# Conditioned two-layer trunk: Fourier mixing, retention, gated feed-forward, final norm

A Trainium2 kernel in Tile, and a series of changes to it. Each change is traced through the code, then its result is given.

`trunk` loads weights through the sync queue into `raw`, splits them on ScalarE and VectorE into `high` and `low`, and multiplies the parts on TensorE into eight `ps` banks. `run` walks `program` and splits weights up to `LOOK = 4` steps past the entry it has reached, `issue` loads `LOADS = 4` pieces further, and Tile's slots and dependencies order the rest. A `Unit` forms its result from seven products, "1", "2", "6", "7", "5", "3" and "4"; `Quarters.half` writes their operands into tags `a0` to `a13`, one slot each, "1" and "2" from token half 0, and "7", "6" and "5" once token half 1 is there. `first_units` starts three units around the work on token half 1, and no other printed line adds `last_sums`, so retention's head 0 also comes through it. There u0 and u1 are the "v" and "qk" units, because `gated` has room for one quarter in `r["early"]` and `first_units` runs products "2" and "5" of both.

## The inputs

The reference program's inputs, by name, type and shape:

~~~text
x: float32 [1, 512, 1024]
c: float32 [1, 1024]
w_ada: float32 [2, 1024, 6144]
b_ada: float32 [2, 6144]
norm_mix_g: float32 [2, 1024]
norm_ffn_g: float32 [2, 1024]
w_fourier_out: float32 [1, 1024, 1024]
w_ret_in: float32 [1, 1024, 6144]
w_ret_out: float32 [1, 2048, 1024]
w_ffn_in: float32 [2, 1024, 5632]
w_ffn_out: float32 [2, 2816, 1024]
final_norm_g: float32 [1024]
w_ada_final: float32 [1024, 2048]
b_ada_final: float32 [2048]
~~~

## The kernel

This version passes the check below. Parts that the changes do not touch are left out, as marked.

~~~python
import math
import numpy as np
import concourse.bass as bass
import concourse.tile as tile
from concourse import mybir
from concourse._compat import with_exitstack
from concourse.masks import make_identity
F32 = mybir.dt.float32
F32R = mybir.dt.float32r
I32 = mybir.dt.int32
AF = mybir.ActivationFunctionType
ALU = mybir.AluOpType
P = 128
D = 1024
S = 512
DEPTH = 2
H = 4
DK = 256
DV = 512
FF = 2816
EPS = 1e-6
NT = S // P
ND = D // P
UNITS = FF // 256
SCALES = [(0, 1), (0, 4), (1, 1), (1, 4), (2, 1)]
VECTORS = SCALES + [(i, ch) for i in range(DEPTH) for ch in (0, 2, 3, 5)] + [(2, 0)]
FFN_SUPER = [(0, 3), (3, 2), (5, 2), (7, 2), (9, 2)]
FFN_AFTER = {3: [0], 5: [1], 7: [2], 10: [3, 4]}
MASK_W = 896
LOOK = 4
LOADS = 4
SUMS = 2
URGENT = 500
def _plan():
    plan = {}
    def put(name, w, layer, k0, nk, c0, nc):
        plan[name] = (w, layer, k0, nk, c0, nc)
# ... lines 38 to 103 left out
    def rows(x):
        return x.reshape(-1, P, x.shape[1]).transpose(1, 0, 2).reshape(P, -1)
# ... lines 106 to 111 left out
class InOrder:
    def __init__(self, tc, *engines):
        self.tc, self.before = tc, dict.fromkeys(engines)
    def __enter__(self):
        self.known = len(self.tc.nc.cur_bb.bb.instructions)
    def __exit__(self, *_):
        order = mybir.DependencyInfo(mybir.DependencyClass.NoSync, mybir.DependencyReason.DATA)
        for i in self.tc.nc.cur_bb.bb.instructions[self.known :]:
            if i.engine in self.before:
                last = self.before[i.engine]
                if last is not None:
                    self.tc.add_manual_dep(i, last, order, reason="in order")
                self.before[i.engine] = i.name
@with_exitstack
def trunk(ctx, tc, A, where, out):
    nc = tc.nc
    pool = lambda name, bufs, **kw: ctx.enter_context(tc.tile_pool(name=name, bufs=bufs, **kw))
    const = pool("const", 1)
    xpool = pool("x", 1)
    hpool = pool("h", 1)
    raws = pool("raw", 8)
    comb = pool("comb", 1)
    highs = pool("high", 5)
    lows = pool("low", 5)
    big = pool("big", 8)
    tmp = pool("tmp", 8)
    small = pool("small", 2)
    psum = pool("psum", 8, space=bass.MemoryType.PSUM)
    RS = -8192.0
    def ps():
        return psum.tile([P, 512], F32, name="ps")
    def t2k():
        return tmp.tile([P, 512], F32, name="t2k")
    def t4k(dtype=F32):
        return big.tile([P, D], dtype, name="t4k")
    def held(tag, dtype=F32R):
        return hpool.tile([P, D], dtype, name=tag)
    def tok(m):
        return slice(m * P, (m + 1) * P)
    def half(n):
        return slice(n * 512, (n + 1) * 512)
    def f32(ap):
        return ap.bitcast(F32)
    def k2(t):
        return t.rearrange("p (k c) -> p k c", k=2)
    def k4(t):
        return t.rearrange("p (k c) -> p k c", k=4)
    def split(dst_h, dst_l, src):
        nc.scalar.copy(out=dst_h, in_=src)
        nc.vector.tensor_tensor(out=dst_l, in0=src, in1=f32(dst_h), op=ALU.subtract)
    def mm3(o, a, b, first, last, **kw):
        (ah, al), (bh, bl) = a, b
        nc.tensor.matmul(o, ah, bh, start=first, stop=False, **kw)
        nc.tensor.matmul(o, ah, bl, start=False, stop=False, **kw)
        nc.tensor.matmul(o, al, bh, start=False, stop=last, **kw)
    def rsqrt_steps(columns, ys):
        ys += [small.tile([P, 1], F32, name=f"rs_y{n}") for n in range(len(columns))]
        us = [small.tile([P, 1], F32, name=f"rs_u{n}") for n in range(len(columns))]
        every = list(zip(columns, ys, us))
        for m, y, u in every:
            nc.vector.tensor_scalar(
# ... lines 173 to 187 left out
        assert s == RS
    def rsqrt_of(columns):
        ys = []
        for _ in rsqrt_steps(columns, ys):
            pass
        return ys
    def guarded(v, scale):
        m = small.tile([P, 1], F32, name="rs_m")
        nc.vector.tensor_scalar(out=m, in0=v, scalar1=scale, scalar2=EPS, op0=ALU.mult, op1=ALU.add)
        return m
    c_act = const.tile([P, D], F32, name="c_act")
    vectors = const.tile([P, 20 * ND], F32, name="vectors")
    c_cols, gains, bias = vectors[:, 0:ND], vectors[:, ND : 6 * ND], vectors[:, 6 * ND :]
    scratch = pool("scratch", 1, space=bass.MemoryType.DRAM)
    def spot(n, dtype=F32):
        return xpool.tile([P, D], dtype, name=f"x{n}")
    x = [spot(n) for n in range(4)]
    def xt(j):
        return x[j // 2][:, half(j % 2)]
    ident = const.tile([P, P], F32, name="ident")
    warm = small.tile([P, 1], F32, name="warm")
    nc.vector.memset(warm, 0.0)
    nc.scalar.activation(out=warm, in_=warm, func=AF.Silu)
    make_identity(nc, ident)
    one = const.tile([1, S // 2], F32R, name="one")
    program = []
    def add(fn, *needs):
        program.append((needs, fn))
    steps, at, fresh = [], {}, []
    state = {"step": 0, "load": 0, "piece": 0}
    loads, ready, mods, opening, wide = {}, {}, {}, set(), set()
    closing, shares = [], {(0, 1): 2, (0, 0): 2, (0, 3): 4, (0, 4): 4}
    def pieces_of(step):
        if step[0] == "ada" or len(step) != 5:
            return [step]
        kind, i, u, tag, _ = step
        if (kind, i, u) in opening:
            ks = {"1": [(0, 0)], "2": [(1, 0)], "7": [(0, 1), (1, 1)]}
        else:
            ks = {"1": [(0, 0)], "2": [(1, 0), (0, 1)], "6": [(1, 1)]}
        return [(kind, i, u, k, s) for k, s in ks.get(tag, [])]
    def issue(upto):
        while state["load"] < min(upto, len(fresh)):
            name = fresh[state["load"]]
            w, n = where[name]
            if name[:3] in wide and name[4] == 1:
                t = t4k()
            elif name[:3] == ("ada", 0, 1) and name[3] >= 4:
                t = highs.tile([P, D], F32, name="high")
            elif name[:3] == ("ada", 0, 0) and name[3] < 4:
                t = lows.tile([P, D], F32, name="low")
            else:
                t = raws.tile([P, D], F32, name="raw")
            state["last"] = nc.sync.dma_start(out=t, in_=A[w][n])
            loads[name] = t
            state["load"] += 1
    def high_low(raw):
        h = highs.tile([P, D], F32R, name="high")
        low = lows.tile([P, D], F32R, name="low")
        split(h, low, raw)
        return h, low
    def use_next():
        step = steps[state["step"]]
        state["step"] += 1
        state["piece"] += len(pieces_of(step))
        issue(state["piece"] + LOADS)
        if step[0] == "ada":
            conditioning(step, loads.pop(step))
        elif len(step) == 5:
            ready[step] = combined(step)
        else:
            h, low = (k2(t) for t in high_low(loads.pop(step)))
            ready[step] = [(h[:, k, :], low[:, k, :]) for k in range(2)]
    def combined(step):
        kind, i, u, tag, _ = step
        r = lambda k, s: loads[kind, i, u, k, s]
        def minus(dst, p, q, eng=nc.vector):
            eng.tensor_tensor(out=dst, in0=p, in1=q, op=ALU.subtract)
        if tag == "1":
            o = high_low(r(0, 0))
        elif tag == "2":
            o = high_low(r(1, 0))
            if (kind, i, u) not in opening:
                minus(r(0, 0), r(0, 1), r(0, 0))
        elif tag == "7":
            if (kind, i, u) in opening:
                minus(r(0, 0), r(0, 1), r(0, 0))
                minus(r(0, 1), r(1, 1), r(0, 1))
            o = high_low(loads.pop((kind, i, u, 0, 1)))
        elif tag == "6":
            t2 = comb.tile([P, D], F32, name="t2")
            minus(t2, r(1, 1), r(0, 0))
            minus(r(1, 0), r(1, 0), t2)
            o = high_low(t2)
            if (kind, i, u) not in opening:
                minus(r(0, 1), r(1, 1), r(0, 1))
        else:
            o = high_low(loads.pop((kind, i, u, *{"5": (0, 0), "3": (1, 1), "4": (1, 0)}[tag])))
        return k4(o[0]), k4(o[1])
    def settle(key, q=ND - 1):
        if key not in shares:
            q = ND - 1
        last = at["ada", *key, q]
        while state["step"] <= last:
            use_next()
        for name, it in closing:
            if name[:2] == key and name[2] <= q:
                for _ in it:
                    pass
    def run():
        for needs, fn in program:
            if needs:
                upto = max(at[n] for n in needs) + 1 + LOOK
                while state["step"] < min(upto, len(steps)):
                    use_next()
            fn(*[ready.pop(n) for n in needs])
    def conditioning(step, t):
        _, i, ch, q = step
        n = i * 6 + ch
        if q == 0:
            mods[i, ch] = const.tile([P, ND], F32, name=f"mod{n}")
        v = mods[i, ch]
        nc.vector.scalar_tensor_tensor(
            out=t, in0=t, scalar=1.0, in1=c_act, op0=ALU.mult, op1=ALU.mult, accum_out=v[:, q : q + 1]
        )
        for _, it in closing:
            next(it, None)
        size = shares.get((i, ch), ND)
        if (q + 1) % size == 0:
            closing.append(((i, ch, q), closed(i, ch, q + 1 - size, q)))
    def closed(i, ch, first, q):
        v = mods[i, ch][:, first : q + 1]
        cols = lambda n: slice(n * ND + first, n * ND + q + 1)
        nc.vector.tensor_tensor(out=v, in0=v, in1=bias[:, cols(VECTORS.index((i, ch)))], op=ALU.add)
        yield
        if (i, ch) in SCALES:
            nc.vector.tensor_tensor(out=v, in0=v, in1=gains[:, cols(SCALES.index((i, ch)))], op=ALU.mult)
    def part(t):
        return slice(t * 256, (t + 1) * 256)
    class Norm:
        def __init__(self, i, sc, sh):
            self.key = (i, sc), (i, sh)
            self.turned, self.mean, self.r = {}, {}, {}
            self.start()
        def sums(self, t, j):
            for c in range(2):
                if j in (0, 4, 7):
                    self.turned[t, c] = ps()
                o = self.turned[t, c]
                nc.tensor.transpose(o[:, tok(j % 4)], xt(j)[:, part(t)][:, tok(c)], ident)
                if j not in (3, 6, 7):
                    continue
                cols = slice(0 if j < 7 else 384, 512 if j != 6 else 384)
                ss = small.tile([P, 1], F32, name=f"ss{c}{j}")
                with tc.high_priority(offset=URGENT):
                    nc.scalar.activation(out=o[:, cols], in_=o[:, cols], func=AF.Square, accum_out=ss)
                    if j == 3:
                        nc.vector.tensor_scalar(out=ss, in0=ss, scalar1=1.0 / D, scalar2=EPS, op0=ALU.mult, op1=ALU.add)
                    else:
                        nc.vector.scalar_tensor_tensor(
                            out=ss, in0=ss, scalar=1.0 / D, in1=self.mean[t, c], op0=ALU.mult, op1=ALU.add
                        )
                self.mean[t, c] = ss
        def rate(self, t):
            o = ps()
            self.r[t] = o[:, 0:256]
            with tc.high_priority(offset=URGENT):
                rs = rsqrt_of([self.mean[t, c] for c in range(2)])
            for c, r in enumerate(rs):
                nc.tensor.transpose(o[:, tok(c)], r.broadcast_to([P, P]), ident)
        def spread(self, t, k):
            for key in self.key:
                settle(key, 4 * k + 3)
            with tc.high_priority(offset=URGENT):
                for _ in self.half(t, k):
                    pass
        def scale(self, t):
            self.rate(t)
            for key in self.key:
                settle(key)
            with tc.high_priority(offset=URGENT), InOrder(tc, mybir.EngineType.Activation):
                first, second = (self.half(t, k) for k in range(2))
                next(first)
                for _ in first:
                    next(second)
                for _ in second:
                    pass
        def modulated(self, t, j, dst, high=None):
            sc, sh = (mods[k][:, j : j + 1] for k in self.key)
            nc.vector.scalar_tensor_tensor(
                out=dst, in0=xt(j)[:, part(t)], scalar=sc, in1=self.r[t], op0=ALU.mult, op1=ALU.mult
            )
            if high is not None:
                nc.scalar.activation(out=high, in_=dst, func=AF.Identity, bias=sh)
            nc.scalar.activation(out=dst, in_=dst, func=AF.Identity, bias=sh)
    class Quarters(Norm):
        TAGS = {"1": 0, "2": 1, "6": 2, "3": 3, "7": 4, "5": 5, "4": 6}
        def start(self):
            self.h, self.l, self.q = {}, {}, {}
        def half(self, t, k):
            q = t4k()
            halves = [half(n) for n in range(2)]
            def held_of(tag):
                n = self.TAGS[tag]
                h, low = held(f"a{n}"), held(f"a{n + 7}")
                self.h[tag], self.l[tag] = k4(h), k4(low)
                return h, low
            def parts(tag, src):
                split(*held_of(tag), src)
            def combine(dst, p, q, op):
                nc.vector.tensor_tensor(out=dst, in0=p, in1=q, op=op)
            self.q[t, k] = q
            h = None
            if t == 0:
                h, low = held_of("12"[k])
            for j in range(4):
                self.modulated(t, 4 * k + j, q[:, part(j)], h and h[:, part(j)])
                if k and j % 2:
                    yield
            if t == 0:
                for c in halves:
                    combine(low[:, c], q[:, c], f32(h[:, c]), ALU.subtract)
            elif k == 0:
                yield
                a11 = self.q[0, 0]
                h, low = held_of("7")
                for c in halves:
                    combine(a11[:, c], a11[:, c], q[:, c], ALU.subtract)
                    nc.scalar.copy(out=h[:, c], in_=a11[:, c])
                    yield
                for c in halves:
                    combine(low[:, c], a11[:, c], f32(h[:, c]), ALU.subtract)
            else:
                a11, a12, a21 = (self.q.pop(n) for n in ((0, 0), (0, 1), (1, 0)))
                h, low = held_of("6")
                for c in halves:
                    combine(a11[:, c], q[:, c], a11[:, c], ALU.subtract)
                    split(h[:, c], low[:, c], a11[:, c])
                combine(a21, a21, q, ALU.add)
                parts("5", a21)
# ... lines 428 to 431 left out
        def op(self, t):
            return self.h[t], self.l[t]
    class Final(Norm):
        def start(self):
            pass
        def half(self, t, k):
            for j in range(4 * k, 4 * k + 4, 2):
                y = t2k()
                for i in range(2):
                    self.modulated(t, j + i, y[:, part(i)])
                nc.sync.dma_start(out=out[j * P : (j + 2) * P, part(t)].rearrange("(k p) t -> p k t", p=P), in_=k2(y))
                yield
    def add_gated(key, j, sl, o):
        nc.vector.scalar_tensor_tensor(
            out=xt(j)[:, sl], in0=o, scalar=mods[key][:, j : j + 1], in1=xt(j)[:, sl], op0=ALU.mult, op1=ALU.add
        )
    def out_product(a, names, key, tail, ns=range(2)):
        last = 2 * len(names[0]) - 1
        for n in ns:
            banks = []
            for i, name in enumerate(names[n]):
                def act(w, n=n, i=i, banks=banks):
                    if i == 0:
                        banks += [ps() for _ in range(4)]
                    if 2 * i + 1 == last:
                        settle(key)
                    for j in range(4):
                        for k, b in enumerate(w):
                            kt = 2 * i + k
                            mm3(banks[j], [t[:, tok(j)] for t in b], a(kt), kt == 0, kt == last)
                        if 2 * i + 1 == last:
                            add_gated(key, 4 * n + j, slice(0, S), banks[j])
                add(act, name)
                if tail:
                    tail.pop(0)()
    def out_product_last(a, names, key, following, ns=range(2)):
        w, squared = {}, []
        def act(t, n, *pieces):
            if t == 0:
                w[n] = [b for piece in pieces for b in piece]
                if n == ns[0]:
                    settle(key)
                    made["norm"] = following()
            nxt = made["norm"]
            if ns[0] == n:
                squared.extend((t, j) for j in range(4 * n))
            for c in range(4):
                j = 4 * n + c
                o = ps()[:, 0:256]
                for k, b in enumerate(w[n]):
                    first, last = k == 0, k == len(w[n]) - 1
                    b, m = [p[:, tok(c)] for p in b], [p[:, part(t)] for p in a(k)]
                    mm3(o, b, m, first, last)
                with tc.high_priority(offset=URGENT):
                    add_gated(key, j, part(t), o)
                squared.append((t, j))
                while len(squared) > SUMS:
                    nxt.sums(*squared.pop(0))
                if (t, j) == (1, 3 if ns[0] == 0 else 6):
                    nxt.rate(0)
                    nxt.spread(0, 0)
                    if ns[0] == 0:
                        nxt.spread(0, 1)
        for t in range(2):
            for n in ns:
                add(lambda *p, t=t, n=n: act(t, n, *p), *(names[n] if t == 0 else ()))
    def last_sums():
        for j in range(ND - SUMS, ND):
            made["norm"].sums(1, j)
    made = {}
    def fourier():
        hs = S // 2
        f = []
        def front():
            tab, xin, cs = [], {}, []
            nc.sync.dma_start(out=vectors, in_=A["vectors"])
            for n in range(2):
                o = ps()
                for j in range(4):
                    nc.tensor.transpose(o[:, tok(j)], c_cols[:, 4 * n + j : 4 * n + j + 1].broadcast_to([P, P]), ident)
                cs.append(o)
            ch = []
            for p in range(2):
                for m in (p, p + 2):
                    xin[m] = t4k()
                    nc.sync.dma_start(out=xin[m], in_=A["x"][tok(m), :])
                t = held(f"a{12 + p}", F32)
                nc.sync.dma_start(out=t[:, 0 : S + 2], in_=A["t_seq"][:, p * (S + 2) : (p + 1) * (S + 2)])
                tab.append(t[:, 0 : S + 2])
                ch.append(t[:, D - 3 * P :])
            issue(8)
            for p in range(2):
                nc.sync.dma_start(out=ch[p], in_=A["t_ch"][:, 3 * p * P : 3 * (p + 1) * P])
            issue(12)
            banks = {}
            def turn(m):
                for k in range(2):
                    o = ps()
                    for j in range(4):
                        nc.tensor.transpose(o[:, tok(j)], xin[m][:, tok(4 * k + j)], ident)
                    for i in range(2):
# ... lines 533 to 535 left out
                        elif m == 2:
                            nc.scalar.copy(out=dst[:, :, hs : hs + 1], in_=src[:, :, 0:1])
                            nc.scalar.copy(out=dst[:, :, S - P + 1 : S], in_=src[:, :, P - 1 : 0 : -1])
                        else:
                            nc.scalar.copy(out=dst[:, :, hs + 1 : hs + 1 + P], in_=src[:, :, ::-1])
            tabs, means, e, o, eh, el, oh, ol = ([] for _ in range(8))
            halves = [half(n) for n in range(2)]
            for p in range(2):
                th, tl = (held(f"a{2 * p + n}")[:, 0 : S + 2] for n in range(2))
                tabs.append((th, tl))
                for n, v in enumerate((eh, el, oh, ol)):
                    v.append(held(f"a{4 + 4 * p + n}"))
                e.append(t4k())
                o.append(t4k())
            def table_low(p):
                nc.vector.tensor_tensor(out=tabs[p][1], in0=tab[p], in1=f32(tabs[p][0]), op=ALU.subtract)
            def squares(p):
                means.append([])
                for m, junk in ((p, el[p]), (p + 2, ol[p])):
                    ss = small.tile([P, 1], F32, name=f"ss{m}")
                    nc.scalar.activation(out=junk, in_=xin[m], func=AF.Square, accum_out=ss)
                    means[p].append(ss)
            def fold(p, c):
                nc.vector.scalar_tensor_tensor(
                    out=e[p][:, c], in0=xin[p][:, c], scalar=rs[0], in1=o[p][:, c], op0=ALU.mult, op1=ALU.add
                )
                nc.scalar.copy(out=eh[p][:, c], in_=e[p][:, c])
                yield
                nc.vector.scalar_tensor_tensor(
                    out=o[p][:, c], in0=xin[p][:, c], scalar=rs[0], in1=o[p][:, c], op0=ALU.mult, op1=ALU.subtract
                )
                nc.scalar.copy(out=oh[p][:, c], in_=o[p][:, c])
                yield
            def scaled(p):
                for c in halves:
                    if p:
                        nc.scalar.mul(out=o[p][:, c], in_=xin[p + 2][:, c], mul=rs[1])
                    else:
                        nc.vector.tensor_scalar(
                            out=o[p][:, c], in0=xin[p + 2][:, c], scalar1=rs[1], scalar2=None, op0=ALU.mult
                        )
            def lows_of(p):
                for c in halves:
                    nc.vector.tensor_tensor(out=el[p][:, c], in0=e[p][:, c], in1=f32(eh[p][:, c]), op=ALU.subtract)
                    nc.vector.tensor_tensor(out=ol[p][:, c], in0=o[p][:, c], in1=f32(oh[p][:, c]), op=ALU.subtract)
                    yield
            with InOrder(tc, mybir.EngineType.Activation):
                for n in range(2):
                    nc.scalar.activation(out=one[:, n::2], in_=ident[0:1, :], func=AF.Copy, scale=0.0, bias=float(n))
                nc.vector.tensor_scalar(out=gains, in0=gains, scalar1=1.0 / RS, scalar2=None, op0=ALU.mult)
                scales = bias[:, 0 : len(SCALES) * ND]
                nc.vector.tensor_scalar(out=scales, in0=scales, scalar1=1.0, scalar2=None, op0=ALU.add)
                squares(0)
                for n, c in enumerate(cs):
                    nc.scalar.activation(out=c_act[:, half(n)], in_=c, func=AF.Silu)
                rs = rsqrt_of([guarded(m, 1.0 / D) for m in means[0]])
                squares(1)
                nc.scalar.copy(out=tabs[0][0], in_=tab[0])
# ... lines 594 to 599 left out
                for todo in (fold(0, halves[1]), lows_of(0), range(3)):
                    for _ in todo:
                        next(parts, None)
                rs = more
                nc.scalar.copy(out=tabs[1][0], in_=tab[1])
                scaled(1)
# ... lines 606 to 629 left out
            for g in range(4):
# ... lines 631 to 637 left out
                if g % 2 == 0:
                    o = k2(ps())
                for k in range(2):
                    nc.tensor.matmul(o[:, g % 2, :], ch[k][:, 2 * P :], t[:, k, hs:S], start=k == 0, stop=k == 1)
# ... lines 642 to 648 left out
                turn(2 + g // 2)
            made.update(ch=ch, a=a, sines=sines)
        def halves_of(g):
            ch, a, q = made["ch"], made["a"][g], made["sines"][g]
            tiles = []
            for i in range(2):
                o = ps()
                for k in range(2):
                    nc.tensor.matmul(
                        o[:, 0 : hs + 1], ch[k][:, tok(i)], a[:, k, 0 : hs + 1], start=k == 0, stop=k == 1
                    )
                tiles.append((o, t2k(), k2(held(f"a{4 + 2 * g + i}"))))
            yield
            for (o, t, p), signs in zip(tiles, ((ALU.subtract, ALU.add), (ALU.add, ALU.subtract))):
                nc.scalar.copy(out=t[:, hs : hs + 1], in_=o[:, hs : hs + 1])
                nc.vector.tensor_tensor(out=t[:, 0:hs], in0=o[:, 0:hs], in1=q, op=signs[0])
# ... lines 665 to 669 left out
            for o, t, p in tiles:
                nc.vector.tensor_tensor(out=p[:, 1, :], in0=t, in1=f32(p[:, 0, :]), op=ALU.subtract)
                f.append((p[:, 0, :], p[:, 1, :]))
        going, order = [], InOrder(tc, mybir.EngineType.DVE)
        def lows_of_two(g):
            if g < 4:
                settle((0, 0), 2 * g)
            if g >= 2:
                with tc.high_priority(offset=URGENT):
                    next(going[g - 2], None)
        def sums_of_two(g):
            if g < 3:
                settle((0, 0), 2 * g + 2)
            if 0 < g < 5:
                with tc.high_priority(offset=URGENT):
                    next(going[g - 1])
            if g < 4:
                settle((0, 0), 2 * g + 1)
                a = made["a"][g]
                nc.vector.scalar_tensor_tensor(
                    out=a[:, :, 0], in0=mods[0, 0][:, 2 * g : 2 * g + 2], scalar=float(S), in1=a[:, :, 0],
                    op0=ALU.mult, op1=ALU.add,
                )
                going.append(halves_of(g))
                next(going[g])
        def ordered(fn, *args):
            with order:
                fn(*args)
        add(lambda: ordered(front))
# ... lines 699 to 703 left out
        def between(g):
            add(lambda: ordered(sums_of_two, g))
            add(lambda: ordered(lows_of_two, g + 1))
        out_product(lambda k: f[k], names, (0, 2), [lambda g=g: between(g) for g in range(2, 5)], ns=[0])
        out_product_last(lambda k: f[k], names, (0, 2), lambda: Quarters(0, 4, 3), ns=[1])
    class Unit:
        def __init__(self, kind, i, u, quarter, turned=False, urgent=0):
            self.key, self.quarter, self.turned, self.urgent = (kind, i, u), quarter, turned, urgent
        def p(self, tag):
            add(lambda w: self.product(tag, w), (*self.key, tag, 0))
        def ps(self, tags):
            for tag in tags:
                self.p(tag)
        def product(self, tag, w):
            norm = made["norm"]
            if tag in "127":
                self.__dict__["xwz"["127".index(tag)]] = ps()
            o = {"1": "x", "2": "w", "6": "x", "7": "z", "5": "x", "3": "x", "4": "z"}[tag]
            o = self.__dict__[o]
            each = [(j, k) for k in range(4) for j in range(2)]
            for n, m in ((0, 0), (0, 1), (1, 0)):
                for j, k in each:
                    a = norm.op(tag)[n][:, k, tok(j) if self.turned else slice(0, 256)]
                    b = w[m][:, k, slice(0, 256) if self.turned else tok(j)]
                    if not self.turned:
                        a, b = b, a
                    nc.tensor.matmul(
                        o[:, j * 256 : (j + 1) * 256], a, b, start=tag in "127" and n == m == j == k == 0,
                        stop=n == 1 and k == 3, skip_group_check=True,
                    )
            copies = {"1": "c11", "6": "c21", "5": "c22"}
            plus = {"2": "c11", "5": "c22", "4": "c21"}
            with tc.high_priority(offset=URGENT):
                if tag in copies:
                    t = t2k()
                    nc.scalar.copy(out=t, in_=o)
                    self.__dict__[copies[tag]] = t
                if tag in plus:
                    t = self.__dict__[plus[tag]]
                    nc.vector.tensor_tensor(out=t, in0=t, in1=self.z if tag == "5" else o, op=ALU.add)
            if tag in "2534":
                t, c, done = {"2": (0, 0, "c11"), "5": (1, 1, "c22"), "3": (0, 1, "x"), "4": (1, 0, "c21")}[tag]
                with tc.high_priority(offset=self.urgent):
                    self.quarter(t, c, self.__dict__[done], tag == "3")
    def first_units(u0, u1, u2, channels=False):
        for u in (u0, u1, u2):
            opening.add(u.key)
        wide.add(u1.key)
        spread = lambda t, k: add(lambda: made["norm"].spread(t, k))
        if channels:
            add(last_sums)
            u0.p("1")
            u1.p("1")
            add(lambda: made["norm"].rate(1))
            spread(1, 0)
            u2.p("1")
            spread(0, 1)
            u0.ps("72")
            spread(1, 1)
            u1.p("2")
            u2.p("2")
        else:
            u0.p("1")
            add(last_sums)
            u0.p("2")
            u1.p("1")
            add(lambda: made["norm"].scale(1))
            u1.p("2")
            u2.ps("12")
            u0.p("7")
        for u, t in ((u0, "6"), (u1, "7"), (u0, "5"), (u1, "6"), (u0, "3"), (u0, "4"), (u1, "5")):
            u.p(t)
    def swiglu(hid):
        c = {}
        def quarter(t, s, a, in_psum):
            if s == 0:
                nc.scalar.activation(out=a, in_=a, func=AF.Silu)
            c[t, s] = a
            if not c.keys() >= {(t, 0), (t, 1)}:
                return
            sg, up = c[t, 0], c[t, 1]
            if t == 0:
                c["hid"] = k2(t4k(F32R)), k2(t4k(F32R))
            h, low = c["hid"]
            sl = slice(t * 256, (t + 1) * 256)
            nc.vector.tensor_tensor(out=sg, in0=up, in1=sg, op=ALU.mult)
            split(h[:, :, sl], low[:, :, sl], k2(sg))
            if t == 1:
                hid.extend((h[:, j, :], low[:, j, :]) for j in range(2))
        return quarter
    def ffn(i, following):
        hid, tail = [], []
        units = [Unit("fi", i, u, swiglu(hid)) for u in range(UNITS)]
        def drain():
            if tail:
                tail.pop(0)()
        def out_of(s):
            u0, nu = FFN_SUPER[s]
            names = [[("fo", i, u, n) for u in range(u0, u0 + nu)] for n in range(2)]
            a = lambda k: hid[2 * u0 + k]
            if s + 1 < len(FFN_SUPER):
                out_product(a, names, (i, 5), tail)
            else:
                out_product_last(a, names, (i, 5), following)
        first_units(*units[:3], channels=i == 0)
        for n in range(1, UNITS):
            u = units[n]
# ... lines 811 to 816 left out
            elif n > 2:
# ... lines 818 to 820 left out
                drain()
                u.ps("675")
            tail.extend([lambda u=u: u.p("3"), lambda u=u: u.p("4")])
            for s in FFN_AFTER.get(n, []):
                out_of(s)
    def retention(i, following):
        r, tail, banks = {}, [], {}
        turns = lambda h, *ms: add(lambda: [turn(m, h) for m in ms])
        def drain():
            if tail:
                tail.pop(0)()
        def keep_x():
            for n in range(4):
                r["x", n] = scratch.tile([P, D], F32, name=f"keep{n}")
                nc.sync.dma_start(out=r["x", n], in_=x[n])
        def load_rot(n):
            r["rot"] = k2(spot(n))
            with tc.issue_after(state["last"].ins):
                nc.sync.dma_start(out=r["rot"], in_=A["t_rot"].rearrange("p (k t) -> p k t", t=S))
        def load_mask(h):
            r["mask"] = spot(0)
            nc.sync.dma_start(out=r["mask"][:, 0:MASK_W], in_=A["t_mask"][:, h * MASK_W : (h + 1) * MASK_W])
        def rotary():
            new = {}
            def quarter(t, s, a, in_psum):
                if s not in new:
                    new[s] = r["qk"[s]] = k2(t4k(F32R)), k2(t4k(F32R))
                hi, lo = new[s]
                sl = slice(t * 256, (t + 1) * 256)
                u, v = t2k(), t2k()
                nc.vector.tensor_tensor(out=k2(u), in0=k2(a), in1=r["rot"][:, :, sl], op=ALU.mult)
                nc.vector.tensor_tensor(out=k2(v), in0=k2(a), in1=r["rot"][:, ::-1, sl], op=ALU.mult)
                nc.vector.tensor_tensor(out=u[:, 0:256], in0=u[:, 0:256], in1=u[:, 256:512], op=ALU.subtract)
                nc.vector.tensor_tensor(out=u[:, 256:512], in0=v[:, 0:256], in1=v[:, 256:512], op=ALU.add)
                split(hi[:, :, sl], lo[:, :, sl], k2(u))
            return quarter
        def values_in():
            new = {}
            def quarter(t, s, a, in_psum):
                if t not in new:
                    new[t] = r["v", t] = k2(t4k(F32R)), k2(t4k(F32R))
                vh, vl = new[t]
                sl = slice(s * 256, (s + 1) * 256)
                split(vh[:, :, sl], vl[:, :, sl], k2(a))
            return quarter
        def gated():
            def quarter(t, s, a, in_psum):
                sg = t2k() if in_psum else a
                nc.scalar.activation(out=sg, in_=a, func=AF.Silu)
                if "yn" in r:
                    times(t, s, sg)
                else:
                    r["early"] = t, s, sg
            return quarter
        def times(t, s, sg):
            yn = r["yn"][t][:, :, s * 256 : (s + 1) * 256]
            nc.vector.tensor_tensor(out=yn, in0=yn, in1=k2(sg), op=ALU.mult)
        def scores(st):
            sc = ps()
            (qh, ql), (kh, kl) = r["q"], r["k"]
            for d in range(2):
                mm3(sc, (kh[:, d, tok(st)], kl[:, d, tok(st)]), (qh[:, d, :], ql[:, d, :]), d == 0, d == 1)
            p = k2(spot(1 + st % 2, F32R))
            pf = t2k()
            a = S - P - st * P
            nc.vector.tensor_tensor(out=pf, in0=sc, in1=r["mask"][:, a : a + S], op=ALU.mult)
            split(p[:, 0, :], p[:, 1, :], pf)
            r["p", st] = p
        def values():
# ... lines 890 to 900 left out
            for m in range(NT):
                st6 = small.tile([P, 6], F32, name="st6")
                mv = small.tile([P, 2], F32, name="mv")
                sc = small.tile([P, 1], F32, name="gn_scale")
                sh = small.tile([P, 1], F32, name="gn_shift")
# ... lines 906 to 915 left out
        def turn(m, h):
# ... lines 917 to 919 left out
            if h < H - 1:
                if m == 0:
                    r["z", h] = scratch.tile([P, 4, S], F32, name=f"z{h}")
# ... lines 923 to 931 left out
        def load_z(h, tags):
            parts = [k2(held(t) if tags else t4k(F32R)) for t in tags or range(4)]
            r["zz", h] = [parts[0:2], parts[2:4]]
            for k in range(4):
                t = t2k()
                nc.sync.dma_start(out=t, in_=r["z", h][:, k, :])
                zh, zl = r["zz", h][k // 2]
                split(zh[:, k % 2, :], zl[:, k % 2, :], t)
# ... lines 940 to 955 left out
        def unit(kind, h):
            quarter, turned = {"qk": (rotary, False), "v": (values_in, True), "g": (gated, True)}[kind]
            return Unit(kind, 0, h, quarter(), turned, URGENT if h else 0)
        def later(u):
            tail.extend([lambda: u.p("3"), lambda: u.p("4")])
# ... lines 961 to 1016 left out
        def back():
            for n in range(4):
                x[n] = spot(n)
                nc.sync.dma_start(out=x[n], in_=r["x", n])
# ... lines 1021 to 1025 left out
    def chunk(i, ch):
        return [("ada", i, ch, q) for q in range(ND)]
    def phase(fn, *args):
        start = len(program)
        fn(*args)
        return [n for needs, _ in program[start:] for n in needs]
    def mix(blocks, extra, skip, every):
        order = list(blocks[:skip])
        for n, b in enumerate(blocks[skip:]):
            if extra and n % every == 0:
                order.append(extra.pop(0))
            order.append(b)
        assert not extra
        return order
# ... lines 1040 to 1056 left out
def kernel(**inputs):
# ... lines 1058 to 1072 left out
    for name, a in arrays.items():
        a = np.ascontiguousarray(a)
        feeds[f"in_{name}"] = a
        A[name] = nc.dram_tensor(f"in_{name}", a.shape, mybir.dt.from_np(a.dtype), kind="ExternalInput").ap()
    out = nc.dram_tensor("out_y", (D, S), F32, kind="ExternalOutput").ap()
# ... lines 1078 to 1082 left out
~~~

## The check

Each version is built for the chip and then run in the instruction-level simulator with its race detector on. The run must end, and the outputs must be finite and agree with the reference within bounds. A version can fail by a data race (a PSUM bank conflict among them), a semaphore race, a deadlock, NaN or inf, wrong values, a read of memory that it has not written, or a refusal by the build. The simulator fills memory that was never written with NaN and refuses most reads of bytes that still belong to an earlier tile. Tile gives a tile its slot at its first write; tiles of one tag take their slots in the order in which the code first writes them, while other ready work may be reordered; a deadlock over slots is found when the kernel is built.

## Change 1, to the kernel above

This one passes the check and is taken as given; a later change starts from it.

~~~diff
--- before.py
+++ after.py
@@ -215,7 +215,7 @@
         program.append((needs, fn))
     steps, at, fresh = [], {}, []
     state = {"step": 0, "load": 0, "piece": 0}
-    loads, ready, mods, opening, wide = {}, {}, {}, set(), set()
+    loads, ready, mods, opening, wide, homes = {}, {}, {}, set(), set(), {}
     closing, shares = [], {(0, 1): 2, (0, 0): 2, (0, 3): 4, (0, 4): 4}
     def pieces_of(step):
         if step[0] == "ada" or len(step) != 5:
~~~

## Change 2, to the kernel above

~~~diff
--- before.py
+++ after.py
@@ -767,9 +767,10 @@
             add(last_sums)
             u0.p("2")
             u1.p("1")
+            u2.p("1")
             add(lambda: made["norm"].scale(1))
             u1.p("2")
-            u2.ps("12")
+            u2.p("2")
             u0.p("7")
         for u, t in ((u0, "6"), (u1, "7"), (u0, "5"), (u1, "6"), (u0, "3"), (u0, "4"), (u1, "5")):
             u.p(t)
~~~

In the branch of `first_units` without `channels`, the change puts product "1" of `u2` ahead of `scale(1)` and leaves its product "2" after that of `u1`. Two things are to be checked: whether the new order of first writes to `high`, `low` and `raw` lets every slot come free around the Activation chain in `scale`, and whether the eight `ps` banks suffice with `u2.x` open during `rate(1)`.

The entry of `u2`'s "1" lets `run` split at most four steps further: u1 "2", u2 "2", u0 "7", u0 "6". They take four of the five `high` and `low` slots, because the four products before `scale(1)` read only `norm.op("1")` and `norm.op("2")`, written for token half 0, and release theirs. In `raw`, (0, 0) and (1, 0) of three units and u0's (0, 1) and (1, 1) make eight of eight, and the split of u0 "7" releases (0, 1). The Activation chain holds only instructions of `self.half`, which write `t4k` and `held` tiles; in `t4k` four `q`, u1's two wide pieces and, in retention, u0's pair make eight of eight. No link waits for a weight slot.

A `ps` tile is one of eight banks. At `rate(1)` u0.x, u1.x, u2.x and its own `o` are open. The `turned` banks end with the `Square` passes that `rate(1)` depends on, and u0.w with the add into `c11`. Later u1.w, u2.w and two z banks bring the total to eight.

Verdict: it passes the check.

Result: the version passed the check.

## Change 3, on top of change 1

This one passes the check and is taken as given; later changes start from it.

~~~diff
--- before.py
+++ after.py
@@ -749,6 +749,9 @@
         for u in (u0, u1, u2):
             opening.add(u.key)
         wide.add(u1.key)
+        if not channels:
+            order = [(u0, "1"), (u0, "2"), (u1, "1"), (u2, "1")]
+            homes.update({(*u.key, t, 0): h for (u, t), h in zip(order, [(4, 11), (2, 9), (5, 12), (3, 10)])})
         spread = lambda t, k: add(lambda: made["norm"].spread(t, k))
         if channels:
             add(last_sums)
~~~

## Change 4, on top of change 3

~~~diff
--- before.py
+++ after.py
@@ -241,9 +241,12 @@
             state["last"] = nc.sync.dma_start(out=t, in_=A[w][n])
             loads[name] = t
             state["load"] += 1
-    def high_low(raw):
-        h = highs.tile([P, D], F32R, name="high")
-        low = lows.tile([P, D], F32R, name="low")
+    def high_low(raw, step=None):
+        if step in homes:
+            h, low = (held(f"a{n}") for n in homes[step])
+        else:
+            h = highs.tile([P, D], F32R, name="high")
+            low = lows.tile([P, D], F32R, name="low")
         split(h, low, raw)
         return h, low
     def use_next():
@@ -264,9 +267,9 @@
         def minus(dst, p, q, eng=nc.vector):
             eng.tensor_tensor(out=dst, in0=p, in1=q, op=ALU.subtract)
         if tag == "1":
-            o = high_low(r(0, 0))
+            o = high_low(r(0, 0), step)
         elif tag == "2":
-            o = high_low(r(1, 0))
+            o = high_low(r(1, 0), step)
             if (kind, i, u) not in opening:
                 minus(r(0, 0), r(0, 1), r(0, 0))
         elif tag == "7":
@@ -327,7 +330,7 @@
     class Norm:
         def __init__(self, i, sc, sh):
             self.key = (i, sc), (i, sh)
-            self.turned, self.mean, self.r = {}, {}, {}
+            self.turned, self.mean, self.r, self.rs = {}, {}, {}, {}
             self.start()
         def sums(self, t, j):
             for c in range(2):
@@ -348,12 +351,15 @@
                             out=ss, in0=ss, scalar=1.0 / D, in1=self.mean[t, c], op0=ALU.mult, op1=ALU.add
                         )
                 self.mean[t, c] = ss
+        def steps(self, t):
+            with tc.high_priority(offset=URGENT):
+                self.rs[t] = rsqrt_of([self.mean[t, c] for c in range(2)])
         def rate(self, t):
+            if t not in self.rs:
+                self.steps(t)
             o = ps()
             self.r[t] = o[:, 0:256]
-            with tc.high_priority(offset=URGENT):
-                rs = rsqrt_of([self.mean[t, c] for c in range(2)])
-            for c, r in enumerate(rs):
+            for c, r in enumerate(self.rs[t]):
                 nc.tensor.transpose(o[:, tok(c)], r.broadcast_to([P, P]), ident)
         def spread(self, t, k):
             for key in self.key:
@@ -498,6 +504,7 @@
     def last_sums():
         for j in range(ND - SUMS, ND):
             made["norm"].sums(1, j)
+        made["norm"].steps(1)
     made = {}
     def fourier():
         hs = S // 2
@@ -770,9 +777,10 @@
             add(last_sums)
             u0.p("2")
             u1.p("1")
+            u2.p("1")
             add(lambda: made["norm"].scale(1))
             u1.p("2")
-            u2.ps("12")
+            u2.p("2")
             u0.p("7")
         for u, t in ((u0, "6"), (u1, "7"), (u0, "5"), (u1, "6"), (u0, "3"), (u0, "4"), (u1, "5")):
             u.p(t)
~~~

The change splits the four weights listed in `homes` into `held` tiles, computes `rs[1]` in `last_sums`, and moves `u2`'s product "1" before `scale(1)` when `channels` is false. Two things are to be checked: whether earlier tiles of those tags can be fully read before the lookahead splits overwrite them, and whether the four products' reads can finish before `scale(1)` rewrites the same tags.

`hpool` has one slot per tag, and `homes` sends u0 "1" to `a4`, `a11`, u0 "2" to `a2`, `a9`, u1 "1" to `a5`, `a12`, and u2 "1" to `a3`, `a10`. A split takes its slot when the earlier tile's readers are done. Those are products of the preceding phase, and only four entries of `first_units` pop homed steps, so no earlier reader needs a homed split. Besides its homed tags, the waiting split holds just its `raw` piece, which the unit keeps until "5" or "4" anyway. The wait runs one way.

The four products stand before `scale(1)`. They read `norm.op("1")` and `norm.op("2")`, in `a0`, `a7`, `a1` and `a8`, so none needs token half 1, and each frees the tags that `half(1, 0)` and `half(1, 1)` write. `steps(1)` follows `sums(1, 6)` and `sums(1, 7)`, so `mean[1, c]` is complete. At `scale(1)` at most u1 "2", u2 "2", u0 "7" and u0 "6" are split ahead, four of five `high` slots.

Verdict: it passes the check.

Result: the version passed the check.

## Change 5, on top of change 3

~~~diff
--- before.py
+++ after.py
@@ -241,9 +241,12 @@
             state["last"] = nc.sync.dma_start(out=t, in_=A[w][n])
             loads[name] = t
             state["load"] += 1
-    def high_low(raw):
-        h = highs.tile([P, D], F32R, name="high")
-        low = lows.tile([P, D], F32R, name="low")
+    def high_low(raw, step=None):
+        if step in homes:
+            h, low = (held(f"a{n}") for n in homes[step])
+        else:
+            h = highs.tile([P, D], F32R, name="high")
+            low = lows.tile([P, D], F32R, name="low")
         split(h, low, raw)
         return h, low
     def use_next():
@@ -264,9 +267,9 @@
         def minus(dst, p, q, eng=nc.vector):
             eng.tensor_tensor(out=dst, in0=p, in1=q, op=ALU.subtract)
         if tag == "1":
-            o = high_low(r(0, 0))
+            o = high_low(r(0, 0), step)
         elif tag == "2":
-            o = high_low(r(1, 0))
+            o = high_low(r(1, 0), step)
             if (kind, i, u) not in opening:
                 minus(r(0, 0), r(0, 1), r(0, 0))
         elif tag == "7":
@@ -327,7 +330,7 @@
     class Norm:
         def __init__(self, i, sc, sh):
             self.key = (i, sc), (i, sh)
-            self.turned, self.mean, self.r = {}, {}, {}
+            self.turned, self.mean, self.r, self.rs = {}, {}, {}, {}
             self.start()
         def sums(self, t, j):
             for c in range(2):
@@ -348,12 +351,15 @@
                             out=ss, in0=ss, scalar=1.0 / D, in1=self.mean[t, c], op0=ALU.mult, op1=ALU.add
                         )
                 self.mean[t, c] = ss
+        def steps(self, t):
+            with tc.high_priority(offset=URGENT):
+                self.rs[t] = rsqrt_of([self.mean[t, c] for c in range(2)])
         def rate(self, t):
+            if t not in self.rs:
+                self.steps(t)
             o = ps()
             self.r[t] = o[:, 0:256]
-            with tc.high_priority(offset=URGENT):
-                rs = rsqrt_of([self.mean[t, c] for c in range(2)])
-            for c, r in enumerate(rs):
+            for c, r in enumerate(self.rs[t]):
                 nc.tensor.transpose(o[:, tok(c)], r.broadcast_to([P, P]), ident)
         def spread(self, t, k):
             for key in self.key:
@@ -498,6 +504,7 @@
     def last_sums():
         for j in range(ND - SUMS, ND):
             made["norm"].sums(1, j)
+        made["norm"].steps(1)
     made = {}
     def fourier():
         hs = S // 2
@@ -757,9 +764,9 @@
             add(last_sums)
             u0.p("1")
             u1.p("1")
+            u2.p("1")
             add(lambda: made["norm"].rate(1))
             spread(1, 0)
-            u2.p("1")
             spread(0, 1)
             u0.ps("72")
             spread(1, 1)
@@ -770,9 +777,10 @@
             add(last_sums)
             u0.p("2")
             u1.p("1")
+            u2.p("1")
             add(lambda: made["norm"].scale(1))
             u1.p("2")
-            u2.ps("12")
+            u2.p("2")
             u0.p("7")
         for u, t in ((u0, "6"), (u1, "7"), (u0, "5"), (u1, "6"), (u0, "3"), (u0, "4"), (u1, "5")):
             u.p(t)
~~~

The change places the `homes` weights in `held` tiles, computes `rs[1]` in `last_sums`, and moves `u2`'s product "1" before `rate(1)` or `scale(1)` in both branches. Two things are to be checked: whether each `held` tag passes from its earlier tile to the weights and then to `scale(1)` without a cycle, and whether the `channels` branch's earlier lookahead leaves slots for `spread(1, 0)`.

Each homed tag gets three tiles in code order: one of the preceding phase, the weight, and an operand for token half 1. The first is read by earlier products, which use no homed weight. The second is read by products "1" of u0, u1 and u2 and "2" of u0, all before `scale(1)`, with activations in `a0`, `a7`, `a1` and `a8`. The weight waits for the first tile and the operand for the weight, never the reverse, so no cycle forms.

In the `channels` branch `phase` collects only `needs`, and `rate` and `spread` have none. The weight steps, and with them the first writes to `raw`, `high` and `low`, keep their order. Before `spread(1, 0)` the lookahead holds at most u0 "7", u0 "2", u1 "2" and u2 "2", four of five slots. `spread(1, 0)` takes one `t4k` tile; all four `q` and u1's two wide pieces make six of eight. Open banks are u0.x, u1.x, u2.x and two `rate` tiles, five of eight.

Verdict: it passes the check.

Result: the version passed the check.

## Change 6, on top of change 3

~~~diff
--- before.py
+++ after.py
@@ -241,9 +241,12 @@
             state["last"] = nc.sync.dma_start(out=t, in_=A[w][n])
             loads[name] = t
             state["load"] += 1
-    def high_low(raw):
-        h = highs.tile([P, D], F32R, name="high")
-        low = lows.tile([P, D], F32R, name="low")
+    def high_low(raw, step=None):
+        if step in homes:
+            h, low = (held(f"a{n}") for n in homes[step])
+        else:
+            h = highs.tile([P, D], F32R, name="high")
+            low = lows.tile([P, D], F32R, name="low")
         split(h, low, raw)
         return h, low
     def use_next():
@@ -264,9 +267,9 @@
         def minus(dst, p, q, eng=nc.vector):
             eng.tensor_tensor(out=dst, in0=p, in1=q, op=ALU.subtract)
         if tag == "1":
-            o = high_low(r(0, 0))
+            o = high_low(r(0, 0), step)
         elif tag == "2":
-            o = high_low(r(1, 0))
+            o = high_low(r(1, 0), step)
             if (kind, i, u) not in opening:
                 minus(r(0, 0), r(0, 1), r(0, 0))
         elif tag == "7":
@@ -327,7 +330,7 @@
     class Norm:
         def __init__(self, i, sc, sh):
             self.key = (i, sc), (i, sh)
-            self.turned, self.mean, self.r = {}, {}, {}
+            self.turned, self.mean, self.r, self.rs = {}, {}, {}, {}
             self.start()
         def sums(self, t, j):
             for c in range(2):
@@ -348,12 +351,15 @@
                             out=ss, in0=ss, scalar=1.0 / D, in1=self.mean[t, c], op0=ALU.mult, op1=ALU.add
                         )
                 self.mean[t, c] = ss
+        def steps(self, t):
+            with tc.high_priority(offset=URGENT):
+                self.rs[t] = rsqrt_of([self.mean[t, c] for c in range(2)])
         def rate(self, t):
+            if t not in self.rs:
+                self.steps(t)
             o = ps()
             self.r[t] = o[:, 0:256]
-            with tc.high_priority(offset=URGENT):
-                rs = rsqrt_of([self.mean[t, c] for c in range(2)])
-            for c, r in enumerate(rs):
+            for c, r in enumerate(self.rs[t]):
                 nc.tensor.transpose(o[:, tok(c)], r.broadcast_to([P, P]), ident)
         def spread(self, t, k):
             for key in self.key:
@@ -757,9 +763,9 @@
             add(last_sums)
             u0.p("1")
             u1.p("1")
+            u2.p("1")
             add(lambda: made["norm"].rate(1))
             spread(1, 0)
-            u2.p("1")
             spread(0, 1)
             u0.ps("72")
             spread(1, 1)
@@ -770,9 +776,10 @@
             add(last_sums)
             u0.p("2")
             u1.p("1")
+            u2.p("1")
             add(lambda: made["norm"].scale(1))
             u1.p("2")
-            u2.ps("12")
+            u2.p("2")
             u0.p("7")
         for u, t in ((u0, "6"), (u1, "7"), (u0, "5"), (u1, "6"), (u0, "3"), (u0, "4"), (u1, "5")):
             u.p(t)
~~~

The change places the `homes` weights in `held` tiles, moves `u2`'s product "1" before `rate(1)` or `scale(1)`, and has `rate` call a new `steps` when `rs` lacks `t`. Two things are to be checked: whether earlier tiles of those `held` tags are fully read before the lookahead splits land, and whether the `channels` branch can still obtain its `ps` banks and `t4k` slots.

`high_low(raw, step)` sends homed steps to `a2` to `a5` and `a9` to `a12`, one slot each. At the end of `ffn(0)` the earlier tiles are operands of products "6", "3", "7" and "5". `out_of(4)` reads `hid[18]` to `hid[21]`, and unit 10 appends the last two after its "4". So every product of the eleven units stands ahead of four `fo` steps, all that `LOOK` spans, and the homed steps come after those. Before `ffn(1)`, too, only entries of `first_units` pop a homed step, so no earlier reader waits for a split. The four homed products stand before `scale(1)` and take their activations from token half 0, so they free the tags that it rewrites.

In the `channels` branch u0.x, u1.x, u2.x, the bank of `self.r[0]`, which `spread(0, 1)` still reads, and the one of `rate(1)` are open: five of eight. `steps` works in `small`. u0's z and w bring it to seven. In `t4k` four `q` and u1's two wide pieces make six of eight; `c["hid"]` is taken only at product "3", after `spread(1, 1)`. Both pools suffice.

Verdict: it passes the check.

Result: the version passed the check.

## Change 7, on top of change 3

~~~diff
--- before.py
+++ after.py
@@ -241,9 +241,12 @@
             state["last"] = nc.sync.dma_start(out=t, in_=A[w][n])
             loads[name] = t
             state["load"] += 1
-    def high_low(raw):
-        h = highs.tile([P, D], F32R, name="high")
-        low = lows.tile([P, D], F32R, name="low")
+    def high_low(raw, step=None):
+        if step in homes:
+            h, low = (held(f"a{n}") for n in homes[step])
+        else:
+            h = highs.tile([P, D], F32R, name="high")
+            low = lows.tile([P, D], F32R, name="low")
         split(h, low, raw)
         return h, low
     def use_next():
@@ -264,9 +267,9 @@
         def minus(dst, p, q, eng=nc.vector):
             eng.tensor_tensor(out=dst, in0=p, in1=q, op=ALU.subtract)
         if tag == "1":
-            o = high_low(r(0, 0))
+            o = high_low(r(0, 0), step)
         elif tag == "2":
-            o = high_low(r(1, 0))
+            o = high_low(r(1, 0), step)
             if (kind, i, u) not in opening:
                 minus(r(0, 0), r(0, 1), r(0, 0))
         elif tag == "7":
@@ -327,7 +330,7 @@
     class Norm:
         def __init__(self, i, sc, sh):
             self.key = (i, sc), (i, sh)
-            self.turned, self.mean, self.r = {}, {}, {}
+            self.turned, self.mean, self.r, self.rs = {}, {}, {}, {}
             self.start()
         def sums(self, t, j):
             for c in range(2):
@@ -348,12 +351,15 @@
                             out=ss, in0=ss, scalar=1.0 / D, in1=self.mean[t, c], op0=ALU.mult, op1=ALU.add
                         )
                 self.mean[t, c] = ss
+        def steps(self, t):
+            with tc.high_priority(offset=URGENT):
+                self.rs[t] = rsqrt_of([self.mean[t, c] for c in range(2)])
         def rate(self, t):
+            if t not in self.rs:
+                self.steps(t)
             o = ps()
             self.r[t] = o[:, 0:256]
-            with tc.high_priority(offset=URGENT):
-                rs = rsqrt_of([self.mean[t, c] for c in range(2)])
-            for c, r in enumerate(rs):
+            for c, r in enumerate(self.rs[t]):
                 nc.tensor.transpose(o[:, tok(c)], r.broadcast_to([P, P]), ident)
         def spread(self, t, k):
             for key in self.key:
@@ -770,9 +776,10 @@
             add(last_sums)
             u0.p("2")
             u1.p("1")
+            u2.p("1")
             add(lambda: made["norm"].scale(1))
             u1.p("2")
-            u2.ps("12")
+            u2.p("2")
             u0.p("7")
         for u, t in ((u0, "6"), (u1, "7"), (u0, "5"), (u1, "6"), (u0, "3"), (u0, "4"), (u1, "5")):
             u.p(t)
~~~

The change places the `homes` weights in `held` tiles, has `rate` call a new `steps`, and moves `u2`'s product "1" before `scale(1)` when `channels` is false. Two things are to be checked: whether the four products have read `a2`–`a5` and `a9`–`a12` before `scale(1)` writes them, and whether earlier tiles of those tags can be released before the lookahead splits write there.

Without `channels` the product entries before `scale(1)` are u0 "1", u0 "2", u1 "1" and u2 "1", the four that `homes` lists. `Unit.product` reads `norm.op("1")` or `norm.op("2")` for them, tiles `a0`, `a7`, `a1`, `a8` from `half(0, 0)` and `half(0, 1)`. Each group of 24 matmuls therefore runs without token half 1, into u0.x, u0.w, u1.x and u2.x, four of eight banks. `held_of("7")`, `held_of("6")` and `held_of("5")` then get their single slots once those matmuls have read them. `rate(1)` finds no `rs[1]` and calls `steps(1)`, with `mean[1, c]` completed by `last_sums`.

The lookahead meets the homed steps from the `t == 0` entries of `out_product_last`. The earlier tiles are read by products of the phase that ends there. None of these pops a homed step, so none waits for a split, and, besides its homed tags, the waiting split holds only a `raw` piece that later steps need anyway. At `scale(1)` at most u1 "2", u2 "2", u0 "7" and u0 "6" are in `high`, four of five.

Verdict: it passes the check.

Result: the version passed the check.

## Change 8, on top of change 3

~~~diff
--- before.py
+++ after.py
@@ -241,9 +241,12 @@
             state["last"] = nc.sync.dma_start(out=t, in_=A[w][n])
             loads[name] = t
             state["load"] += 1
-    def high_low(raw):
-        h = highs.tile([P, D], F32R, name="high")
-        low = lows.tile([P, D], F32R, name="low")
+    def high_low(raw, step=None):
+        if step in homes:
+            h, low = (held(f"a{n}") for n in homes[step])
+        else:
+            h = highs.tile([P, D], F32R, name="high")
+            low = lows.tile([P, D], F32R, name="low")
         split(h, low, raw)
         return h, low
     def use_next():
@@ -264,9 +267,9 @@
         def minus(dst, p, q, eng=nc.vector):
             eng.tensor_tensor(out=dst, in0=p, in1=q, op=ALU.subtract)
         if tag == "1":
-            o = high_low(r(0, 0))
+            o = high_low(r(0, 0), step)
         elif tag == "2":
-            o = high_low(r(1, 0))
+            o = high_low(r(1, 0), step)
             if (kind, i, u) not in opening:
                 minus(r(0, 0), r(0, 1), r(0, 0))
         elif tag == "7":
@@ -327,7 +330,7 @@
     class Norm:
         def __init__(self, i, sc, sh):
             self.key = (i, sc), (i, sh)
-            self.turned, self.mean, self.r = {}, {}, {}
+            self.turned, self.mean, self.r, self.rs = {}, {}, {}, {}
             self.start()
         def sums(self, t, j):
             for c in range(2):
@@ -348,12 +351,15 @@
                             out=ss, in0=ss, scalar=1.0 / D, in1=self.mean[t, c], op0=ALU.mult, op1=ALU.add
                         )
                 self.mean[t, c] = ss
+        def steps(self, t):
+            with tc.high_priority(offset=URGENT):
+                self.rs[t] = rsqrt_of([self.mean[t, c] for c in range(2)])
         def rate(self, t):
+            if t not in self.rs:
+                self.steps(t)
             o = ps()
             self.r[t] = o[:, 0:256]
-            with tc.high_priority(offset=URGENT):
-                rs = rsqrt_of([self.mean[t, c] for c in range(2)])
-            for c, r in enumerate(rs):
+            for c, r in enumerate(self.rs[t]):
                 nc.tensor.transpose(o[:, tok(c)], r.broadcast_to([P, P]), ident)
         def spread(self, t, k):
             for key in self.key:
@@ -498,6 +504,7 @@
     def last_sums():
         for j in range(ND - SUMS, ND):
             made["norm"].sums(1, j)
+        made["norm"].steps(1)
     made = {}
     def fourier():
         hs = S // 2
@@ -750,7 +757,7 @@
             opening.add(u.key)
         wide.add(u1.key)
         if not channels:
-            order = [(u0, "1"), (u0, "2"), (u1, "1"), (u2, "1")]
+            order = [(u, t) for u in (u0, u1) for t in "12"]
             homes.update({(*u.key, t, 0): h for (u, t), h in zip(order, [(4, 11), (2, 9), (5, 12), (3, 10)])})
         spread = lambda t, k: add(lambda: made["norm"].spread(t, k))
         if channels:
@@ -769,9 +776,8 @@
             u0.p("1")
             add(last_sums)
             u0.p("2")
-            u1.p("1")
+            u1.ps("12")
             add(lambda: made["norm"].scale(1))
-            u1.p("2")
             u2.ps("12")
             u0.p("7")
         for u, t in ((u0, "6"), (u1, "7"), (u0, "5"), (u1, "6"), (u0, "3"), (u0, "4"), (u1, "5")):
~~~

The change homes products "1" and "2" of `u0` and `u1` in `held` tiles, runs all four before `scale(1)`, and computes `rs[1]` in `last_sums`. Two things are to be checked: whether the lookahead splits into those tags can wait for their earlier tiles without a cycle, and whether all four products finish reading before `scale(1)` rewrites the tags.

The homed steps are popped only by entries of `first_units`, so the readers of the earlier tiles never wait for a homed split. All four products precede `scale(1)` and read `a0`, `a7`, `a1`, `a8`, so they finish first. Both places close.

What decides is `t4k`, with eight slots. In retention product "2" of u0, and now of u1, calls the `quarter` of `values_in` or `rotary` ahead of `scale(1)`, and each takes two tiles. With `q` of (0, 0), (0, 1), (1, 0) and u1's wide piece (1, 1) that is eight; `q` of `half(1, 1)` is the ninth. That half pops the three `q` only after filling its own. The pairs wait for products "3" and "4", which follow "6", whose operand needs the ninth tile. The piece waits for the split of u1 "3", behind u0 "3" in `high`, where u0 "7", u0 "6", u1 "7", u0 "5" and u1 "6" hold all five slots. u0 "7" needs `h`, whose second `nc.scalar.copy` `InOrder` puts behind activations on the missing `q`. The circle is closed.

Verdict: it deadlocks.

Result: the version deadlocked.

~~~text
DeadlockException: Deadlock detected!
Tile high_5246 (needed by I-5248, InstTensorCopy from kernel.py::160) is waiting for a slot of tag 'high' (without tag= or offset=, a tile's tag is its name) of pool 'high' (bufs=5); all of that tag's slots are held by high_5021, high_5055, high_5152, high_5183, high_5217.
Tile raw_5146 (needed by I-5147, InstDMACopy from kernel.py::241) is waiting for a slot of tag 'raw' (without tag= or offset=, a tile's tag is its name) of pool 'raw' (bufs=8); all of that tag's slots are held by raw_4469, raw_4503, raw_4509, raw_4543, raw_4549, raw_4623, raw_5015, raw_5017.
[cut]
~~~

## Change 9, on top of change 3

~~~diff
--- before.py
+++ after.py
@@ -241,9 +241,12 @@
             state["last"] = nc.sync.dma_start(out=t, in_=A[w][n])
             loads[name] = t
             state["load"] += 1
-    def high_low(raw):
-        h = highs.tile([P, D], F32R, name="high")
-        low = lows.tile([P, D], F32R, name="low")
+    def high_low(raw, step=None):
+        if step in homes:
+            h, low = (held(f"a{n}") for n in homes[step])
+        else:
+            h = highs.tile([P, D], F32R, name="high")
+            low = lows.tile([P, D], F32R, name="low")
         split(h, low, raw)
         return h, low
     def use_next():
@@ -264,9 +267,9 @@
         def minus(dst, p, q, eng=nc.vector):
             eng.tensor_tensor(out=dst, in0=p, in1=q, op=ALU.subtract)
         if tag == "1":
-            o = high_low(r(0, 0))
+            o = high_low(r(0, 0), step)
         elif tag == "2":
-            o = high_low(r(1, 0))
+            o = high_low(r(1, 0), step)
             if (kind, i, u) not in opening:
                 minus(r(0, 0), r(0, 1), r(0, 0))
         elif tag == "7":
@@ -327,7 +330,7 @@
     class Norm:
         def __init__(self, i, sc, sh):
             self.key = (i, sc), (i, sh)
-            self.turned, self.mean, self.r = {}, {}, {}
+            self.turned, self.mean, self.r, self.rs = {}, {}, {}, {}
             self.start()
         def sums(self, t, j):
             for c in range(2):
@@ -348,12 +351,15 @@
                             out=ss, in0=ss, scalar=1.0 / D, in1=self.mean[t, c], op0=ALU.mult, op1=ALU.add
                         )
                 self.mean[t, c] = ss
+        def steps(self, t):
+            with tc.high_priority(offset=URGENT):
+                self.rs[t] = rsqrt_of([self.mean[t, c] for c in range(2)])
         def rate(self, t):
+            if t not in self.rs:
+                self.steps(t)
             o = ps()
             self.r[t] = o[:, 0:256]
-            with tc.high_priority(offset=URGENT):
-                rs = rsqrt_of([self.mean[t, c] for c in range(2)])
-            for c, r in enumerate(rs):
+            for c, r in enumerate(self.rs[t]):
                 nc.tensor.transpose(o[:, tok(c)], r.broadcast_to([P, P]), ident)
         def spread(self, t, k):
             for key in self.key:
@@ -498,6 +504,7 @@
     def last_sums():
         for j in range(ND - SUMS, ND):
             made["norm"].sums(1, j)
+        made["norm"].steps(1)
     made = {}
     def fourier():
         hs = S // 2
@@ -769,9 +776,8 @@
             u0.p("1")
             add(last_sums)
             u0.p("2")
-            u1.p("1")
+            u1.ps("12")
             add(lambda: made["norm"].scale(1))
-            u1.p("2")
             u2.ps("12")
             u0.p("7")
         for u, t in ((u0, "6"), (u1, "7"), (u0, "5"), (u1, "6"), (u0, "3"), (u0, "4"), (u1, "5")):
~~~

The change places the weights listed in `homes` in `held` tiles, computes `rs[1]` in `last_sums`, and runs `u1`'s products "1" and "2" before `scale(1)`, with `u2`'s after. Two things are to be checked: whether `u2`'s product "1" can read `a3` and `a10` before `scale(1)` rewrites them, and whether earlier tiles of the homed tags are released before the lookahead splits need them.

`u2`'s "1" is homed in `a3` and `a10`, which `TAGS` gives to operand "3", and its product stands after `scale(1)`. Its matmuls read `norm.op("1")` and the homed tiles, nothing of token half 1, so they can run before the rewrite. Earlier tiles of the homed tags are read by products that pop no homed step, so the lookahead splits wait one way.

The break is in `t4k`. In retention `values_in` and `rotary` take two tiles each at product "2" of u0 and u1, both now ahead of `scale(1)`. Those four, `q` of (0, 0), (0, 1), (1, 0) and u1's wide piece (1, 1) fill eight slots, and `q` of `half(1, 1)` finds none. That half pops the three `q` later. The pairs need "3" and "4", which follow "6", made from the missing `q`. The piece needs the split of u1 "3", behind u0 "3"; u0 "7", u0 "6", u1 "7", u0 "5" and u1 "6" hold all five `high` slots. u0 "7" waits for `h`, chained behind `modulated` on the missing `q`: deadlock.

Verdict: it deadlocks.

Result: the version deadlocked.

~~~text
DeadlockException: Deadlock detected!
Tile raw_5146 (needed by I-5147, InstDMACopy from kernel.py::241) is waiting for a slot of tag 'raw' (without tag= or offset=, a tile's tag is its name) of pool 'raw' (bufs=8); all of that tag's slots are held by raw_4469, raw_4503, raw_4509, raw_4543, raw_4549, raw_4623, raw_5015, raw_5017.
Tile high_5246 (needed by I-5248, InstTensorCopy from kernel.py::160) is waiting for a slot of tag 'high' (without tag= or offset=, a tile's tag is its name) of pool 'high' (bufs=5); all of that tag's slots are held by high_5021, high_5055, high_5152, high_5183, high_5217.
[cut]
~~~
